# A change to a kernel

A Trainium2 kernel in raw Bass. Each change is traced through the code before it is run; then its result is given, and at the end why.

## The inputs

From the reference program:

~~~python
D_MODEL = 2048
BATCH = 1
SEQ = 256
DEPTH = 1
N_MEM = 256
EPS = 1e-6
DA_HEADS = 8
DA_QK_DIM = 64
DA_V_DIM = 2 * DA_QK_DIM
DA_ROT_DIM = DA_QK_DIM // 4
ROPE_THETA = 500000.0
Q_BLOCK = 128
RET_HEADS = 8
RET_QK_DIM = 64
RET_V_DIM = 128
RET_ROT_BASE = 10000.0
RET_CHUNK = 128
MEM_HEADS = 4
MEM_HEAD_DIM = 256
D_FF = 256 * (-(-(8 * D_MODEL) // (3 * 256)))
DA_Q_W = DA_HEADS * 2 * DA_QK_DIM
DA_K_W = DA_HEADS * 2 * DA_QK_DIM
DA_V_W = DA_HEADS * DA_V_DIM
RET_Q_W = RET_HEADS * RET_QK_DIM
RET_K_W = RET_HEADS * RET_QK_DIM
RET_V_W = RET_HEADS * RET_V_DIM
RET_G_W = RET_HEADS * RET_V_DIM
MEM_W = MEM_HEADS * MEM_HEAD_DIM
N_BRANCH = 3
GATE_W = N_BRANCH * D_MODEL
IN_SIZES = (DA_Q_W, DA_K_W, DA_V_W, RET_Q_W, RET_K_W, RET_V_W, RET_G_W, MEM_W, GATE_W)
IN_COLS = DA_Q_W + DA_K_W + DA_V_W + RET_Q_W + RET_K_W + RET_V_W + RET_G_W + MEM_W + GATE_W
kernel_name = 'hybrid_diffattn_retention_memxattn_swiglu'
_drawn_inputs = setup_inputs
def setup_inputs(seed: int = 0) -> dict:
    key = jax.random.key(seed)
    ks = jax.random.split(key, 32)
    f32 = jnp.float32
    def w(k, shape, fan_in):
        return jax.random.normal(k, shape, f32) * (fan_in ** -0.5)
    def gain(k, shape):
        return 1.0 + 0.02 * jax.random.normal(k, shape, f32)
    L, D = DEPTH, D_MODEL
    return {
        'x': jax.random.normal(ks[0], (BATCH, SEQ, D), f32),
        'mem': jax.random.normal(ks[1], (BATCH, N_MEM, D), f32),
        'positions': jnp.broadcast_to(jnp.arange(SEQ, dtype=jnp.int32)[None, :], (BATCH, SEQ)),
        'attn_norm_g': gain(ks[2], (L, D)),
        'w_in': w(ks[3], (L, D, IN_COLS), D),
        'da_q_norm_g': gain(ks[4], (L, DA_QK_DIM)),
        'da_k_norm_g': gain(ks[5], (L, DA_QK_DIM)),
        'da_lambda_q1': 0.1 * jax.random.normal(ks[6], (L, DA_QK_DIM), f32),
        'da_lambda_k1': 0.1 * jax.random.normal(ks[7], (L, DA_QK_DIM), f32),
        'da_lambda_q2': 0.1 * jax.random.normal(ks[8], (L, DA_QK_DIM), f32),
        'da_lambda_k2': 0.1 * jax.random.normal(ks[9], (L, DA_QK_DIM), f32),
        'da_subln_g': gain(ks[10], (L, DA_V_DIM)),
        'ret_norm_g': gain(ks[11], (L, RET_V_DIM)),
        'mem_norm_g': gain(ks[12], (L, D)),
        'w_mem_kv': w(ks[13], (L, D, 2 * MEM_W), D),
        'mem_q_norm_g': gain(ks[14], (L, MEM_HEAD_DIM)),
        'mem_k_norm_g': gain(ks[15], (L, MEM_HEAD_DIM)),
        'w_o_da': w(ks[16], (L, DA_V_W, D), DA_V_W),
        'w_o_ret': w(ks[17], (L, RET_V_W, D), RET_V_W),
        'w_o_mem': w(ks[18], (L, MEM_W, D), MEM_W),
        'w_out': w(ks[19], (L, D, D), D),
        'ffn_norm_g': gain(ks[20], (L, D)),
        'w_ffn_gate': w(ks[21], (L, D, D_FF), D),
        'w_ffn_up': w(ks[22], (L, D, D_FF), D),
        'w_ffn_down': w(ks[23], (L, D_FF, D), D_FF),
    }
def setup_inputs(seed=0):
    import zlib
    import numpy as np
    out = dict(_drawn_inputs(seed))
    spreads = {}
    factors = {'attn_norm_g': 2.802,
     'da_q_norm_g': 7.353,
     'da_k_norm_g': 6.263,
     'da_lambda_q1': 5.128,
     'da_lambda_k2': 8.0,
     'da_subln_g': 5.853,
     'ret_norm_g': 8.0,
     'mem_norm_g': 8.0,
     'mem_q_norm_g': 8.0,
     'mem_k_norm_g': 8.0,
     'ffn_norm_g': 4.287}
    for name, (base, spread) in spreads.items():
        noise = np.random.default_rng([zlib.crc32(name.encode()), seed]).standard_normal(out[name].shape)
        drawn = base * np.exp(spread * noise) if base else spread * noise
        out[name] = __import__('jax').numpy.asarray(drawn.astype(out[name].dtype))
    for name, factor in factors.items():
        out[name] = (out[name] * factor).astype(out[name].dtype)
    return out
~~~

## The kernel

This version passes the check below. Parts that the changes do not touch are left out, as marked.

~~~python
from contextlib import ExitStack
import numpy as np
import concourse.bass as bass
from concourse import mybir
F32 = mybir.dt.float32
F32R = mybir.dt.float32r
I32 = mybir.dt.int32
ALU = mybir.AluOpType
ACT = mybir.ActivationFunctionType
AX = mybir.AxisListType
P = 128
D = 2048
TB = 2
TOK = TB * P
NCOL = 512
KD = D // P
EPS = 1e-6
LAMBDA_INIT = 0.2
DA_H, DA_D, DA_V, DA_ROT = 8, 64, 128, 16
# ... lines 20 to 22 left out
D_FF = 5632
NF = D_FF // NCOL
DA_Q0, DA_K0, DA_V0 = 0, 1024, 2048
# ... lines 26 to 29 left out
G_KV, G_MQ, G_PROJ, G_MB, G_DB, G_RB, G_OUT, G_F0, G_F = 0, 32, 48, 144, 192, 240, 288, 320, 336
G_END = G_F + 24 * (NF - 1)
PAIRS = G_END + 8
U_KV, U_MQ, U_PROJ, U_MB, U_DB, U_RB, U_OUT, U_F0, U_F = 0, 2, 3, 9, 13, 17, 21, 23, 24
U_END = U_F + 3 * (NF - 1)
# ... lines 35 to 43 left out
def program(nc, x, mem, positions, attn_norm_g, w_in, da_q_norm_g, da_k_norm_g, da_lambda_q1, da_lambda_k1,
# ... lines 45 to 47 left out
    ds = bass.ds
    NROT = DA_ROT // 2 + RT_D // 2
    R1 = DA_ROT // 2
    with ExitStack() as ctx:
        def sb(name, shape, dt=F32):
            return ctx.enter_context(nc.sbuf_tensor(name, shape, dt))
        def sem(name):
            return ctx.enter_context(nc.semaphore(name))
# ... lines 56 to 58 left out
        hT_hi = sb("hT_hi", [P, KD, TOK], F32R)
        hT_lo = sb("hT_lo", [P, KD, TOK], F32R)
        oT_hi = sb("oT_hi", [P, KD, TOK], F32R)
        oT_lo = sb("oT_lo", [P, KD, TOK], F32R)
        proj = sb("proj", [P, TB, GATE0])
        kvm = sb("kvm", [P, TB, D])
        sq = sb("sq", [P, TB, 2, 256])
        qn = sb("qn", [P, TB, 2, 256])
# ... lines 67 to 71 left out
        g_da = sb("g_da", [P, 2, DA_D])
# ... lines 73 to 81 left out
        trig = sb("trig", [P, 2, TB, NROT])
# ... lines 83 to 85 left out
        rstd = sb("rstd", [P, 16])
# ... lines 87 to 102 left out
        tmp2 = pm_flat[:, 768:1280].rearrange("p (n c) -> p n c", n=4)
        dec = pm_flat[:, 768:1280].rearrange("p (j c) -> p j c", j=2)
        tanh_g = qn[:, :, :, P:2 * P]
# ... lines 106 to 109 left out
        g_rows = pm_flat[0:3 * KD, 768:768 + P]
        gt = proj[:, :, MQ0:MQ0 + NCOL]
        sg = proj[:, :, MQ0 + NCOL:MQ0 + 2 * NCOL]
        acc = [ctx.enter_context(nc.psum_tensor(f"acc{i}", [P, TB, NCOL], F32)) for i in range(2)]
        at = ctx.enter_context(nc.psum_tensor("at", [P, 4, 512], F32))
        loaded = [sem(f"loaded{i}") for i in range(RING)]
# ... lines 116 to 122 stand in the diff
        zeroed, masks = sem("zeroed"), sem("masks")
        gcol_ps, gcol_ok = sem("gcol_ps"), sem("gcol_ok")
        row_sq, row_sum, row_mean, row_root = sem("row_sq"), sem("row_sum"), sem("row_mean"), sem("row_root")
        row_half = sem("row_half")
        col_ps, col_hi, col_lo = sem("col_ps"), sem("col_hi"), sem("col_lo")
        setup_v, setup_a = sem("setup_v"), sem("setup_a")
        out_done = sem("out_done")
        def phase_sems(tag, names):
            return {n: sem(f"{tag}_{n}") for n in names}
        M = phase_sems("mem", "squared summed mean root normed turned copied scored maxed negmax exped recip "
                              "pT_ps pT ov onorm oT_ps hi lo".split())
        A = phase_sems("da", "squared summed mean root scaled gained rprod rot turned copied scored masked maxed negmax "
                             "exped recip lrecip second mixed pT_ps pT ov osq osum omean oroot onorm oT_ps hi lo".split())
        R = phase_sems("ret", "decays tanh rprod rot turned copied scored weighed ov osq osum omean oroot onorm gmul "
                              "gated oT_ps hi lo".split())
        merged = sem("merged")
        ff_ps, ff_hi, ff_lo = sem("ff_ps"), sem("ff_hi"), sem("ff_lo")
        block = ctx.enter_context(nc.Block())
        def tiles(w, row0, col0):
            return w[ds(row0, 2 * P), ds(col0, NCOL)].rearrange("(k p) n -> p k n", p=P)
# ... lines 143 to 145 left out
        def _(sp):
            def load(w, row0, col0, g, s):
                if not (isinstance(g, int) and g < RING):
                    sp.wait_ge(lo_done, g - RING + 1)
                sp.dma_start(raw[:, s % RING], tiles(w, row0, col0)).then_inc(loaded[s % RING], 16)
            def load_chunk(w, row0, col0, g, s, n=KD // 2):
                for k in range(n):
# ... lines 153 to 164 stand in the diff
            for k in range(4, 8):
                load(w_kv2, 2 * P * k, 0, k, k)
            for dst, src in ((g_da[:, 0], da_q_norm_g), (g_da[:, 1], da_k_norm_g), (g_mem[:, 0], mem_q_norm_g),
                             (g_mem[:, 1], mem_k_norm_g), (g_sub[:], da_subln_g), (g_ret[:], ret_norm_g),
                             (lam_in[:, 0, 0], da_lambda_q1), (lam_in[:, 0, 1], da_lambda_q2),
                             (lam_in[:, 1, 0], da_lambda_k1), (lam_in[:, 1, 1], da_lambda_k2), (sc[:], shape_consts)):
                const(dst, src[0].partition_broadcast(P), const_in)
            with nc.allow_non_contiguous_dma(reason="256 positions, once"):
                const(pos_i[:], positions[0].rearrange("(t p) -> p t", p=P), const_in)
            with sp.Fori(1, 4) as n:
                load_chunk(w_kv2, 0, n * NCOL, G_KV + n * 8, 0)
            with sp.Fori(0, 2) as n:
# ... lines 177 to 179 left out
            for gate, wo, g0 in ((GATE_MEM, w_o_mem, G_MB), (GATE_DA, w_o_da, G_DB), (GATE_RT, w_o_ret, G_RB)):
# ... lines 181 to 183 left out
                if gate == GATE_DA:
                    sp.wait_ge(A["lo"], 4)
                    for t in range(TB):
                        sp.dma_start(proj[:, t, 0:D], x[0, t * P:(t + 1) * P, :]).then_inc(x_again, 16)
# ... lines 188 to 199 left out
            for n in range(4):
                sp.wait_ge(acc_free[n % 2], U_END + n // 2 + 2)
                sp.dma_start(out[0].rearrange("(t p) n -> p t n", p=P)[:, :, n * NCOL:(n + 1) * NCOL],
                             proj[:, :, n * NCOL:(n + 1) * NCOL]).then_inc(out_done, 16)
            sp.wait_ge(out_done, 64)
        @block.gpsimd
        def _(pool):
# ... lines 207 to 223 left out
            def head_roots(ready, done, i, n):
                pool.wait_ge(ready, i + 1)
                nc.gpsimd.tensor_tensor(rstd[:, 0:n], ms[:, 0:n], minus_half[:, 0:n], ALU.pow).then_inc(done, 1)
# ... lines 227 to 237 left out
        def _(act):
            def high(g, s):
                act.wait_ge(loaded[s % RING], (g // RING + 2) * 16 if isinstance(g, int) else g * 4 + (32 - 4 * (s % RING)))
                act.wait_ge(pair_used, g + 1)
                act.activation(w_hi[:, s % RING], raw[:, s % RING], ACT.Copy).then_inc(hi_done, 1)
            def row_squares(k, ready, src, col0):
                for t in range(TB):
                    act.wait_ge(*ready(t))
                    if k == 1:
                        act.wait_ge(row_sq, t + 1)
                    act.activation(kvm[:, t, :], src[:, t, col0:col0 + D], ACT.Square,
                                   accum_out=row_ss[:, k, t:t + 1]).then_inc(row_sq, 1)
# ... lines 250 to 260 left out
            high_columns(0, range(2), oT_hi, lambda k: g_cols[:, k:k + 1])
            for s in range(RING):
                act.wait_ge(loaded[s], 16)
                act.activation(w_hi[:, s], raw[:, s], ACT.Copy).then_inc(hi_done, 1)
                high_columns(0, range(2 + 2 * s, 4 + 2 * s), oT_hi, lambda k: g_cols[:, k:k + 1])
            high_columns(0, range(10, KD), oT_hi, lambda k: g_cols[:, k:k + 1])
            def memory_kv(i, s):
                if s in (7, 15):
                    if s == 7:
                        act.wait_ge(row_root, 2)
                        act.wait_ge(row_sq, 4)
                    evacuate(i * 16 + (G_KV + s), s // 8, 0, kvm[:, :, ds(i * 1024 + (s // 8) * NCOL, NCOL)])
# ... lines 273 to 279 stand in the diff
                    high_columns(KD, range(2 * s - 16, 2 * s - 14), hT_hi, lambda k: g_cols[:, KD + k:KD + k + 1])
                memory_kv(0, s)
            with act.Fori(1, 2) as i:
# ... lines 283 to 285 left out
            act.activation(trig[:], ang, ACT.Sin).then_inc(setup_a, 1)
            act.activation(lam_e[:], lam_s[:], ACT.Exp).then_inc(setup_a, 1)
            act.wait_ge(row_root, 4)
            for s in range(16):
                if s in (7, 15):
                    c0 = MQ0 + (s // 8) * NCOL
                    evacuate(G_MQ + s, s // 8, 1, proj[:, :, c0:c0 + NCOL])
                high(G_MQ + s, s)
            def projections(i, s, i0):
                if s in (7, 15):
                    evacuate(i * 16 + (G_PROJ + 16 * i0 + s), s // 8, 1,
                             proj[:, :, ds(i * 1024 + (1024 * i0 + (s // 8) * NCOL), NCOL)])
                high(i * 16 + (G_PROJ + 16 * i0 + s), s)
            with act.Fori(0, MEM_H) as i:
                for s in range(16):
                    if s == 0:
                        act.activation(sq[:, :, 0, :], proj[:, :, ds(i * MEM_D + MQ0, MEM_D)], ACT.Square)
                        act.activation(sq[:, :, 1, :], kvm[:, :, ds(i * MEM_D, MEM_D)],
                                       ACT.Square).then_inc(M["squared"], 1)
# ... lines 305 to 317 left out
                                       ACT.Copy).then_inc(M["pT"], 1)
                    if s == 11:
                        act.wait_ge(M["oT_ps"], i + 1)
# ... lines 321 to 329 stand in the diff
                    act.wait_ge(acc_free[1], i + (u0 + 1))
                    act.wait_ge(row_half, 1)
# ... lines 332 to 341 stand in the diff
                        act.wait_ge(A["turned"], i + 1)
# ... lines 343 to 349 stand in the diff
                                e = act.activation(pm[:, b, c0:c1], at[:, b, c0:c1], ACT.Exp,
                                                   bias=nmx[:, b, t:t + 1], scale=DA_D ** -0.5,
                                                   accum_out=den[:, b, t:t + 1])
# ... lines 353 to 359 left out
                    if s == 9:
                        act.wait_ge(A["ov"], i + 1)
                        for j in range(2):
                            e = act.activation(sq[:, j, 0, :], at[:, 2 * j + 1, 0:256], ACT.Square)
                        e.then_inc(A["osq"], 1)
                    if s == 10 and not last:
                        act.wait_ge(A["osum"], i + 1)
                        diff_squares(i + 1)
                    if s == 11:
                        act.wait_ge(A["oT_ps"], i + 1)
# ... lines 370 to 376 stand in the diff
            with act.Fori(0, 4) as i:
                for s in range(12):
                    if s == 0:
                        for j in range(2):
                            e = act.activation(dec[:, j, 0:256], rel[:], ACT.Exp, scale=sc[:, ds(i * 2 + (NROT + j), 1)])
                        e.then_inc(R["decays"], 1)
                        act.activation(tanh_g, proj[:, :, ds(i * 256 + RT_G0, 256)].rearrange(
# ... lines 384 to 388 left out
                    if s == 7:
                        act.wait_ge(R["ov"], i + 1)
                        act.activation(sq[:, :, 0, :], at[:, 3, :].rearrange("p (a b) -> p a b", a=2),
                                       ACT.Square).then_inc(R["osq"], 1)
                    gate(i, s, G_DB, U_DB)
                    if s == 10:
                        act.wait_ge(R["oT_ps"], i + 1)
                        act.activation(oT_hi[:, ds(i * 2, 2), :], at[:, 0, :].rearrange("p (a b) -> p a b", a=2),
                                       ACT.Copy).then_inc(R["hi"], 1)
# ... lines 398 to 408 left out
            def residual_squares(n):
                act.wait_ge(acc_free[n % 2], U_OUT + n // 2 + 2)
                act.wait_ge(row_sq, 4 + 2 * n)
                for t in range(TB):
                    act.activation(kvm[:, t, 0:NCOL], proj[:, t, n * NCOL:(n + 1) * NCOL], ACT.Square,
                                   accum_out=x2_ss[:, t, n:n + 1]).then_inc(row_sq, 1)
            def residual_columns(n):
                high_columns(3 * KD, range(4 * n, 4 * n + 4), hT_hi, lambda k: g_cols[:, 2 * KD + k:2 * KD + k + 1])
            for s in range(32):
                if s == 1:
                    high_columns(2 * KD, range(12, KD), oT_hi, lambda k: 0.5, 8)
                if s >= 8 and s % 8 == 1:
                    residual_squares(s // 8 - 1)
                if s >= 8 and s % 8 == 2:
                    residual_columns(s // 8 - 1)
                high(G_OUT + s, s)
# ... lines 425 to 454 stand in the diff
        def _(v):
            def step(ins, s, value):
                ins.then_inc(s, 1)
                v.wait_ge(s, value)
            def low(g, s):
                v.wait_ge(hi_done, g + (RING + 1))
                v.tensor_tensor(w_lo[:, s % RING], raw[:, s % RING], w_hi[:, s % RING].bitcast(F32),
                                ALU.subtract).then_inc(lo_done, 1)
            def row_means(k):
                for t in range(TB):
                    v.wait_ge(row_sq, 2 * k + t + 1)
                    v.tensor_scalar(row_ms[:, k, t:t + 1], row_ss[:, k, t:t + 1], 1.0 / D, EPS, ALU.mult,
                                    ALU.add).then_inc(row_mean, 1)
            def low_columns(n0, ks, dst, hi, scale, shift=0):
                for k in ks:
                    v.wait_ge(col_hi, n0 + k + 1)
                    v.scalar_tensor_tensor(out=dst[:, (k + shift) % KD, :], in0=at[:, k % 4, 0:TOK], scalar=scale(k),
                                           in1=hi[:, (k + shift) % KD, :].bitcast(F32), op0=ALU.mult,
                                           op1=ALU.subtract).then_inc(col_lo, 1)
            def mean_squares(src, n, width, i, X, summed, mean):
                step(v.tensor_reduce(ss[:, 0:n], src, AX.X, ALU.add), X[summed], i + 1)
                v.tensor_scalar(ms[:, 0:n], ss[:, 0:n], 1.0 / width, EPS, ALU.mult, ALU.add).then_inc(X[mean], 1)
# ... lines 477 to 481 left out
            for s in range(RING):
                v.wait_ge(hi_done, s + 1)
                v.tensor_tensor(w_lo[:, s], raw[:, s], w_hi[:, s].bitcast(F32), ALU.subtract).then_inc(lo_done, 1)
# ... lines 485 to 515 left out
            v.tensor_reduce(lam_s[:], lam_pr[:], AX.X, ALU.add).then_inc(setup_v, 1)
# ... lines 517 to 522 left out
            v.tensor_scalar(half_rstd[:], row_rstd[:, 1, :], 0.5, None, ALU.mult).then_inc(row_half, 1)
            for s in range(16):
                low(G_MQ + s, s)
            with v.Fori(0, MEM_H) as i:
                for s in range(16):
                    if s == 0:
                        v.wait_ge(M["squared"], i + 1)
                        mean_squares(sq[:].rearrange("p t k d -> p (t k) d"), 4, MEM_D, i, M, "summed", "mean")
                        v.wait_ge(M["root"], i + 1)
# ... lines 532 to 538 left out
                    if s == 5:
# ... lines 540 to 542 left out
                        v.tensor_scalar(nmx[:, 0, :], mx[:, 0, :], -MEM_D ** -0.5, None,
                                        ALU.mult).then_inc(M["negmax"], 1)
                    if s == 6:
                        v.wait_ge(M["exped"], i + 1)
                        step(v.reciprocal(rden[:, 0, :], den[:, 0, :]), M["recip"], i + 1)
                    if s == 9:
                        v.wait_ge(M["ov"], i + 1)
                        for t in range(TB):
                            e = v.tensor_scalar(osb[:, t, :], at[:, 0, t * 256:(t + 1) * 256], rden[:, 0, t:t + 1],
                                                None, ALU.mult)
                        e.then_inc(M["onorm"], 1)
                    if s == 11:
                        v.wait_ge(M["hi"], i + 1)
# ... lines 556 to 564 stand in the diff
                    v.wait_ge(acc_free[0], i + (u0 + 2))
                    dst = kvm[:, :, ds(i * NCOL, NCOL)]
                    e = v.scalar_tensor_tensor(out=dst if first else gt, in0=sg, scalar=1.0, in1=acc[1][:],
                                               op0=ALU.add, op1=ALU.mult)
                    e.then_inc(acc_free[1], 1)
                    if not first:
# ... lines 571 to 606 stand in the diff
                                             ALU.add), A["masked"], i + 1)
                        v.tensor_reduce(mx[:, :, 0:1], at[:, :, 0:128], AX.X, ALU.max)
                        step(v.tensor_reduce(mx[:, :, 1:2], at[:, :, 128:384], AX.X, ALU.max), A["maxed"], i + 1)
                        v.tensor_scalar(nmx[:], mx[:], -DA_D ** -0.5, None, ALU.mult).then_inc(A["negmax"], 1)
                    if s == 6:
                        v.wait_ge(A["exped"], i + 1)
                        step(v.reciprocal(rden[:], den[:]), A["recip"], i + 1)
                        step(v.tensor_scalar(lrden[:], rden[:].rearrange("p (j m) t -> p j m t", m=2)[:, :, 1, :],
                                             neg_lam[:, 0:1], None, ALU.mult), A["lrecip"], i + 1)
# ... lines 616 to 627 left out
                    if s == 9:
                        v.wait_ge(A["osq"], i + 1)
                        mean_squares(sq[:, :, 0, :].rearrange("p j (t d) -> p j t d", t=2), 4, DA_V, i, A,
                                     "osum", "omean")
                        v.wait_ge(A["oroot"], i + 1)
                        for j in range(2):
                            for t in range(TB):
                                n = 2 * j + t
                                e = v.scalar_tensor_tensor(out=osb[:, j, t * P:(t + 1) * P],
                                                           in0=at[:, 2 * j + 1, t * P:(t + 1) * P],
                                                           scalar=rstd[:, n:n + 1], in1=g_sub[:], op0=ALU.mult,
# ... lines 639 to 652 stand in the diff
            with v.Fori(0, 4) as i:
                for s in range(12):
                    if s == 0:
                        H = RT_D // 2
                        for t in range(TB):
                            qk = proj[:, t, RT_Q0:RT_V0].rearrange("p (k c) -> p k c", k=2)[:, :, ds(i * 128, 128)]
                            qk = qk.rearrange("p k (j d) -> p k j d", j=2)
                            x1, x2 = qk[:, :, :, 0:H], qk[:, :, :, H:2 * H]
                            sin = trig[:, 0, t, R1:NROT].unsqueeze(1).unsqueeze(1).to_broadcast([P, 2, 2, H])
                            cos = trig[:, 1, t, R1:NROT].unsqueeze(1).unsqueeze(1).to_broadcast([P, 2, 2, H])
                            tv = tmp.rearrange("p n (k j d) -> p n k j d", k=2, j=2)
                            dst = qn[:, t, :, 0:128].rearrange("p k (j d) -> p k j d", j=2)
# ... lines 665 to 667 left out
                            step(v.tensor_tensor(tv[:, 3], x1, sin, ALU.mult), R["rprod"], i * 2 + (t + 1))
                            v.tensor_tensor(dst[:, :, :, 0:H], tv[:, 0], tv[:, 1], ALU.subtract)
                            step(v.tensor_tensor(dst[:, :, :, H:2 * H], tv[:, 2], tv[:, 3], ALU.add), R["rot"],
                                 i * 2 + (t + 1))
# ... lines 672 to 680 left out
                    if s == 7:
# ... lines 682 to 699 left out
                        v.tensor_tensor(o4, o4, tanh_g, ALU.mult).then_inc(R["gated"], 1)
                    if s == 10:
                        v.wait_ge(R["hi"], i + 1)
                        v.tensor_tensor(oT_lo[:, ds(i * 2, 2), :], at[:, 0, :].rearrange("p (a b) -> p a b", a=2),
                                        oT_hi[:, ds(i * 2, 2), :].bitcast(F32), ALU.subtract).then_inc(R["lo"], 1)
# ... lines 705 to 716 left out
            def residual(g, p, dst):
                v.wait_ge(pair_used, g + 1)
                v.tensor_tensor(dst, acc[p][:], dst, ALU.add).then_inc(acc_free[p], 1)
            v.wait_ge(x_again, 32)
            def residual_columns(n):
                low_columns(3 * KD, range(4 * n, 4 * n + 4), hT_lo, hT_hi,
                            lambda k: g_cols[:, 2 * KD + k:2 * KD + k + 1])
            for s in range(32):
                if s == 1:
                    low_columns(2 * KD, range(12, KD), oT_lo, oT_hi, lambda k: 0.5, 8)
                if s >= 8 and s % 8 == 2:
                    residual_columns(s // 8 - 1)
                if s % 8 == 7:
                    n = s // 8
                    residual(G_OUT + s, n % 2, proj[:, :, n * NCOL:(n + 1) * NCOL])
                low(G_OUT + s, s)
# ... lines 733 to 748 stand in the diff
                if s == 3:
                    v.wait_ge(row_sq, 4 + 8)
                    step(v.tensor_reduce(row_ss[:, 2, :], x2_ss[:], AX.X, ALU.add), row_sum, 1)
                    v.tensor_scalar(row_ms[:, 2, :], row_ss[:, 2, :], 1.0 / D, EPS, ALU.mult,
# ... lines 753 to 771 stand in the diff
                    residual(G_END + s, n % 2, proj[:, :, n * NCOL:(n + 1) * NCOL])
                if s < 4:
                    low(G_END + s, s)
        @block.tensor
        def _(pe):
            def pair(g, s, hi, lo, k0, p, first, last, col=None):
                pe.wait_ge(lo_done, g + 1)
                if col is not None:
# ... lines 780 to 788 left out
            def chunk_pair(g, s, hi, lo, k0, kk, nk, u, p, col=None):
                if kk == 0:
                    pe.wait_ge(acc_free[p], u + 1)
                e = pair(g, s, hi, lo, k0 + 2 * kk, p, kk == 0, kk == nk - 1, col)
                e.then_inc(pair_used, 1)
            def turn(out, src):
                return pe.transpose(out, src, ident[:])
            def turn_columns(n0, ks, src, c0):
                for k in ks:
                    if n0 + k >= 4:
                        pe.wait_ge(col_lo, n0 + k - 3)
                    for t in range(TB):
                        e = turn(at[:, k % 4, t * P:(t + 1) * P], src[:, t, c0 + k * P:c0 + (k + 1) * P])
                    e.then_inc(col_ps, 1)
            pe.wait_ge(rows_in, 16 * 3)
# ... lines 804 to 814 stand in the diff
                    for t in range(TB):
                        pe.wait_ge(x_in[t], 16)
                if s >= 7 and s < 15:
                    turn_columns(KD, range(2 * s - 14, 2 * s - 12), proj, D)
            with pe.Fori(1, 2) as i:
                for s in range(16):
                    chunk_pair(i * 16 + (G_KV + s), s, oT_hi, oT_lo, 0, s % 8, 8, i + U_KV, s // 8)
            pe.wait_ge(col_lo, 2 * KD)
            for s in range(16):
                chunk_pair(G_MQ + s, s, hT_hi, hT_lo, 0, s % 8, 8, U_MQ, s // 8)
            with pe.Fori(0, MEM_H) as i:
# ... lines 826 to 865 left out
            def gate_branch(i, s, g0, u0, k0, outputs, count):
                if s == 8:
                    pe.wait_ge(outputs, count)
                if s < 8:
                    chunk_pair(i * 12 + (g0 + s), s, hT_hi, hT_lo, 0, s, 8, i + u0, 0)
                else:
                    chunk_pair(i * 12 + (g0 + s), s, oT_hi, oT_lo, k0, s - 8, 4, i + u0, 1)
            with pe.Fori(0, 4) as i:
                for s in range(12):
                    gate_branch(i, s, G_MB, U_MB, 0, M["lo"], MEM_H)
                    if s == 1:
                        pe.wait_ge(A["rot"], i + 1)
                        for j in range(2):
                            for k in range(2):
                                for t in range(TB):
# ... lines 881 to 887 stand in the diff
                                row = slice(m * DA_D, (m + 1) * DA_D)
                                pe.matmul(at[:, 2 * j + m, 0:128], qkT[row, j, 0:128], qkT[row, j, 256:384],
                                          start=True, stop=True)
# ... lines 891 to 899 left out
                    if s == 8:
                        pe.wait_ge(A["pT"], i + 1)
                        for j in range(2):
                            v0 = proj[:, 0, ds(i * 256 + (DA_V0 + j * P), P)]
                            v1 = proj[:, 1, ds(i * 256 + (DA_V0 + j * P), P)]
                            pe.matmul(at[:, 2 * j + 1, 0:128], pT[:, j, 0:128], v0, start=True, stop=True)
# ... lines 906 to 912 stand in the diff
                                e = turn(at[:, 1, j * 256 + t * P:j * 256 + (t + 1) * P], osb[:, j, t * P:(t + 1) * P])
                        e.then_inc(A["oT_ps"], 1)
            with pe.Fori(0, 4) as i:
                for s in range(12):
                    gate_branch(i, s, G_DB, U_DB, 8, A["lo"], 4)
                    if s == 2:
                        pe.wait_ge(R["rot"], i * 2 + 2)
                        for k in range(2):
                            for t in range(TB):
                                e = turn(at[:, 0, k * 256 + t * P:k * 256 + (t + 1) * P], qn[:, t, k, 0:128])
# ... lines 923 to 945 left out
                            for t in range(TB):
                                e = turn(at[:, 0, j * 256 + t * P:j * 256 + (t + 1) * P], osb[:, t, j * P:(j + 1) * P])
                        e.then_inc(R["oT_ps"], 1)
# ... lines 949 to 957 stand in the diff
            for s in range(32):
                if s == 1:
                    pe.wait_ge(merged, 8)
                    turn_columns(2 * KD, range(12, KD), kvm, 0)
                chunk_pair(G_OUT + s, s, oT_hi, oT_lo, 8 - 16 * (s % 8 > 3), s % 8, 8, U_OUT + s // 16, (s // 8) % 2,
                           2 * KD + 2 * s + 2 if s < 8 else None)
                if s >= 8 and s % 8 == 0:
                    n = s // 8 - 1
                    pe.wait_ge(acc_free[n % 2], U_OUT + n // 2 + 2)
                    turn_columns(3 * KD, range(4 * n, 4 * n + 4), proj, 0)
            def turn_acts(drained):
                pe.wait_ge(acc_free[1], drained)
                for k in range(4):
                    for t in range(TB):
                        c0 = (k % 2) * 256 + t * P
                        e = turn(at[:, k // 2, c0:c0 + P], gt[:, t, k * P:(k + 1) * P])
                e.then_inc(ff_ps, 1)
            for s in range(16):
                chunk_pair(G_F0 + s, s, hT_hi, hT_lo, 0, s % 8, 8, U_F0, s // 8, 3 * KD + 2 * s + 2 if s < 8 else None)
# ... lines 977 to 998 stand in the diff
def kernel(**inputs):
    import concourse.bacc as _bacc
    from concourse.bass_utils import run_bass_kernel_spmd as _run
# ... lines 1002 to 1007 left out
    args.append(nc.dram_tensor("out_0", (1, TOK, D), F32, kind="ExternalOutput").ap())
# ... lines 1009 to 1011 left out
~~~

## The check

Each version is built for the chip and then run in the instruction-level simulator with its race detector on. The run must end, and the outputs must be finite and agree with the reference within bounds. A version can fail by a data race, a semaphore race, a deadlock, NaN or inf, wrong values, a read of memory that it has not written, or a refusal by the build. The simulator fills memory that was never written with NaN and refuses most reads of bytes that still belong to an earlier tile.

## Change 1, to the kernel above

~~~diff
--- before.py
+++ after.py
@@ -116,7 +116,7 @@
         hi_done, lo_done = sem("hi_done"), sem("lo_done")
         pair_used = sem("pair_used")
         acc_free = [sem(f"acc_free{i}") for i in range(2)]
-        mem_in, x_in = [sem(f"mem_in{i}") for i in range(2)], [sem(f"x_in{i}") for i in range(2)]
+        mem_in, x_in = [sem(f"mem_in{i}") for i in range(4)], [sem(f"x_in{i}") for i in range(2)]
         x_again = sem("x_again")
         const_in = sem("const_in")
         rows_in = sem("rows_in")
@@ -153,12 +153,11 @@
                     load(w, row0 + 2 * P * k, col0, g + k, s + k)
             def const(dst, src, done):
                 sp.dma_start(dst, src).then_inc(done, 16)
-            for t in range(TB):
-                sp.dma_start(proj[:, t, 0:D], mem[0, t * P:(t + 1) * P, :]).then_inc(mem_in[t], 16)
-                if t == 0:
-                    for k, g in enumerate((mem_norm_g, attn_norm_g, ffn_norm_g)):
-                        const(g_rows[k * KD:(k + 1) * KD, :], g[0].rearrange("(k p) -> k p", p=P), rows_in)
+            for k, g in enumerate((mem_norm_g, attn_norm_g, ffn_norm_g)):
+                const(g_rows[k * KD:(k + 1) * KD, :], g[0].rearrange("(k p) -> k p", p=P), rows_in)
             for k in range(4):
+                cols = slice(k * NCOL, (k + 1) * NCOL)
+                sp.dma_start(proj[:, :, cols], mem[0].rearrange("(t p) n -> p t n", p=P)[:, :, cols]).then_inc(mem_in[k], 16)
                 load(w_kv2, 2 * P * k, 0, k, k)
             for t in range(TB):
                 sp.dma_start(proj[:, t, D:2 * D], x[0, t * P:(t + 1) * P, :]).then_inc(x_in[t], 16)
@@ -273,7 +272,9 @@
                 high(i * 16 + (G_KV + s), s)
             for s in range(16):
                 if s == 2:
-                    row_squares(0, lambda t: (mem_in[t], 16), proj, 0)
+                    for k in range(3):
+                        act.wait_ge(mem_in[k], 16)
+                    row_squares(0, lambda t: (mem_in[3], 16), proj, 0)
                 if s == 5:
                     row_squares(1, lambda t: (x_in[t], 16), proj, D)
                 if s >= 8:
@@ -321,9 +322,14 @@
                         act.activation(oT_hi[:, ds(i * 2, 2), :], at[:, 1, :].rearrange("p (a b) -> p a b", a=2),
                                        ACT.Copy).then_inc(M["hi"], 1)
                     projections(i, s, 0)
-            with act.Fori(0, 2) as i:
-                for s in range(16):
-                    projections(i, s, 4)
+            def diff_squares(i):
+                act.activation(sq[:, :, 0, :], proj[:, :, ds(i * 256 + DA_Q0, 256)], ACT.Square)
+                act.activation(sq[:, :, 1, :], proj[:, :, ds(i * 256 + DA_K0, 256)],
+                               ACT.Square).then_inc(A["squared"], 1)
+            for n in range(32):
+                if n == 1:
+                    diff_squares(0)
+                projections(n // 16, n % 16, 4)
             def gate(i, s, g0, u0):
                 if s == 8:
                     act.wait_ge(pair_used, i * 12 + (g0 + 8))
@@ -332,10 +338,6 @@
                     for t in range(TB):
                         e = act.activation(sg[:, t], acc[0][:, t, :], ACT.Tanh, scale=half_rstd[:, t:t + 1])
                     e.then_inc(acc_free[0], 1)
-            def diff_squares(i):
-                act.activation(sq[:, :, 0, :], proj[:, :, ds(i * 256 + DA_Q0, 256)], ACT.Square)
-                act.activation(sq[:, :, 1, :], proj[:, :, ds(i * 256 + DA_K0, 256)],
-                               ACT.Square).then_inc(A["squared"], 1)
             def diff_attention(i, last):
                 for s in range(12):
                     if s == 2:
@@ -343,7 +345,7 @@
                         for j in range(2):
                             e = act.activation(qkT[:, j, :], at[:, 2 * j, :], ACT.Copy)
                         e.then_inc(A["copied"], 1)
-                    if s == 5:
+                    if s == 4:
                         act.wait_ge(A["negmax"], i + 1)
                         for b in range(4):
                             for t, (c0, c1) in enumerate(((0, 128), (128, 384))):
@@ -370,7 +372,6 @@
                         act.activation(oT_hi[:, ds(i * 2 + 8, 2), :], at[:, 1, :].rearrange("p (a b) -> p a b", a=2),
                                        ACT.Copy).then_inc(A["hi"], 1)
                     high(i * 12 + (G_MB + s), s)
-            diff_squares(0)
             with act.Fori(0, 3) as i:
                 diff_attention(i, False)
             diff_attention(3, True)
@@ -425,30 +426,35 @@
             residual_squares(3)
             def silu(g, u, f):
                 act.wait_ge(pair_used, g + 1)
-                if not isinstance(f, int):
+                if f is not None:
                     act.wait_ge(acc_free[1], u + 1)
                 for t in range(TB):
                     e = act.activation(sg[:, t], acc[0][:, t, :], ACT.Silu, scale=row_rstd[:, 2, t:t + 1])
                 e.then_inc(acc_free[0], 1)
-            def high_acts(f):
+            def high_acts(f, dst):
                 act.wait_ge(ff_ps, f)
-                act.activation(oT_hi[:, 0:4, :], at[:, 0:2, :].rearrange("p b (a c) -> p (b a) c", a=2),
+                act.activation(dst[:, 0:4, :], at[:, 0:2, :].rearrange("p b (a c) -> p (b a) c", a=2),
                                ACT.Copy).then_inc(ff_hi, 1)
             for s in range(16):
                 if s == 1:
                     residual_columns(3)
                 if s == 8:
                     act.wait_ge(row_root, 6)
-                    silu(G_F0 + 7, U_F0, 0)
+                    silu(G_F0 + 7, U_F0, None)
                 high(G_F0 + s, s)
-            with act.Fori(1, NF) as f:
+            def feed_forward(f, s):
+                if s == 3:
+                    high_acts(f, oT_hi)
+                if s == 8:
+                    silu(f * 24 + (G_F - 24 + 7), f * 3 + (U_F - 3), f)
+                high(f * 24 + (G_F - 24 + s), s)
+            with act.Fori(1, NF - 1) as f:
                 for s in range(24):
-                    if s == 3:
-                        high_acts(f)
-                    if s == 8:
-                        silu(f * 24 + (G_F - 24 + 7), f * 3 + (U_F - 3), f)
-                    high(f * 24 + (G_F - 24 + s), s)
-            high_acts(NF)
+                    feed_forward(f, s)
+            for s in range(24):
+                if s == 19:
+                    high_acts(NF, hT_hi)
+                feed_forward(NF - 1, s)
             for s in range(4):
                 high(G_END + s, s)
         @block.vector
@@ -556,9 +562,43 @@
                         v.tensor_tensor(oT_lo[:, ds(i * 2, 2), :], at[:, 1, :].rearrange("p (a b) -> p a b", a=2),
                                         oT_hi[:, ds(i * 2, 2), :].bitcast(F32), ALU.subtract).then_inc(M["lo"], 1)
                     low(i * 16 + (G_PROJ + s), s)
-            with v.Fori(0, 2) as i:
-                for s in range(16):
-                    low(i * 16 + (G_PROJ + 64 + s), s)
+            def diff_means(i):
+                v.wait_ge(A["squared"], i + 1)
+                mean_squares(sq[:].rearrange("p t k (m d) -> p (t k m) d", d=DA_D), 16, DA_D, i, A,
+                             "summed", "mean")
+            def diff_normalise(i):
+                v.wait_ge(A["root"], i + 1)
+                r = rstd[:].rearrange("p (t k m) -> p t k m", t=2, k=2)
+                for k, c0 in enumerate((DA_Q0, DA_K0)):
+                    e = v.tensor_tensor(qn[:, :, k, :].rearrange("p t (m d) -> p t m d", d=DA_D),
+                                        proj[:, :, ds(i * 256 + c0, 256)].rearrange("p t (m d) -> p t m d", d=DA_D),
+                                        r[:, :, k, :].unsqueeze(3).to_broadcast([P, 2, 4, DA_D]), ALU.mult)
+                step(e, A["scaled"], i + 1)
+                for k in range(2):
+                    q = qn[:, :, k, :].rearrange("p t (m d) -> p t m d", d=DA_D)
+                    e = v.tensor_tensor(q, q, g_da[:, k, :].unsqueeze(1).unsqueeze(1).to_broadcast([P, 2, 4, DA_D]),
+                                        ALU.mult)
+                step(e, A["gained"], i + 1)
+            def diff_rotate(i):
+                q = qn[:].rearrange("p t k (m d) -> p t (k m) d", d=DA_D)
+                sin = trig[:, 0, :, 0:R1].unsqueeze(2).to_broadcast([P, 2, 8, R1])
+                cos = trig[:, 1, :, 0:R1].unsqueeze(2).to_broadcast([P, 2, 8, R1])
+                tv = tmp2.rearrange("p n (t m d) -> p n t m d", t=2, m=8)
+                x1, x2 = q[:, :, :, 0:R1], q[:, :, :, R1:2 * R1]
+                v.tensor_tensor(tv[:, 0], x1, cos, ALU.mult)
+                v.tensor_tensor(tv[:, 1], x2, sin, ALU.mult)
+                v.tensor_tensor(tv[:, 2], x2, cos, ALU.mult)
+                step(v.tensor_tensor(tv[:, 3], x1, sin, ALU.mult), A["rprod"], i + 1)
+                v.tensor_tensor(x1, tv[:, 0], tv[:, 1], ALU.subtract)
+                v.tensor_tensor(x2, tv[:, 2], tv[:, 3], ALU.add).then_inc(A["rot"], 1)
+            for n in range(32):
+                if n == 2:
+                    diff_means(0)
+                if n == 4:
+                    diff_normalise(0)
+                if n == 5:
+                    diff_rotate(0)
+                low(G_PROJ + 64 + n, n)
             def gated(i, s, g0, u0, first, n0):
                 if s == 11:
                     v.wait_ge(pair_used, i * 12 + (g0 + 12))
@@ -571,36 +611,9 @@
                         v.wait_ge(acc_free[1], i + (u0 + 2))
                         v.tensor_tensor(dst, dst, gt, ALU.add).then_inc(merged, 1)
                         v.wait_ge(merged, i + (n0 + 1))
-            def diff_prepare(i):
-                v.wait_ge(A["squared"], i + 1)
-                mean_squares(sq[:].rearrange("p t k (m d) -> p (t k m) d", d=DA_D), 16, DA_D, i, A,
-                             "summed", "mean")
-                v.wait_ge(A["root"], i + 1)
-                r = rstd[:].rearrange("p (t k m) -> p t k m", t=2, k=2)
-                for k, c0 in enumerate((DA_Q0, DA_K0)):
-                    e = v.tensor_tensor(qn[:, :, k, :].rearrange("p t (m d) -> p t m d", d=DA_D),
-                                        proj[:, :, ds(i * 256 + c0, 256)].rearrange("p t (m d) -> p t m d", d=DA_D),
-                                        r[:, :, k, :].unsqueeze(3).to_broadcast([P, 2, 4, DA_D]), ALU.mult)
-                step(e, A["scaled"], i + 1)
-                for k in range(2):
-                    q = qn[:, :, k, :].rearrange("p t (m d) -> p t m d", d=DA_D)
-                    e = v.tensor_tensor(q, q, g_da[:, k, :].unsqueeze(1).unsqueeze(1).to_broadcast([P, 2, 4, DA_D]),
-                                        ALU.mult)
-                step(e, A["gained"], i + 1)
-                q = qn[:].rearrange("p t k (m d) -> p t (k m) d", d=DA_D)
-                sin = trig[:, 0, :, 0:R1].unsqueeze(2).to_broadcast([P, 2, 8, R1])
-                cos = trig[:, 1, :, 0:R1].unsqueeze(2).to_broadcast([P, 2, 8, R1])
-                tv = tmp2.rearrange("p n (t m d) -> p n t m d", t=2, m=8)
-                x1, x2 = q[:, :, :, 0:R1], q[:, :, :, R1:2 * R1]
-                v.tensor_tensor(tv[:, 0], x1, cos, ALU.mult)
-                v.tensor_tensor(tv[:, 1], x2, sin, ALU.mult)
-                v.tensor_tensor(tv[:, 2], x2, cos, ALU.mult)
-                step(v.tensor_tensor(tv[:, 3], x1, sin, ALU.mult), A["rprod"], i + 1)
-                v.tensor_tensor(x1, tv[:, 0], tv[:, 1], ALU.subtract)
-                v.tensor_tensor(x2, tv[:, 2], tv[:, 3], ALU.add).then_inc(A["rot"], 1)
             def diff_attention(i, last):
                 for s in range(12):
-                    if s == 4:
+                    if s == 3:
                         v.wait_ge(A["scored"], i + 1)
                         sd = at[:].rearrange("p b (h c) -> p b h c", h=2)[:, :, :, 0:P]
                         step(v.tensor_tensor(sd, sd, mask[:].unsqueeze(1).unsqueeze(1).to_broadcast([P, 4, 2, P]),
@@ -639,14 +652,15 @@
                                                            op1=ALU.mult)
                         e.then_inc(A["onorm"], 1)
                     if s == 10 and not last:
-                        diff_prepare(i + 1)
+                        diff_means(i + 1)
+                        diff_normalise(i + 1)
+                        diff_rotate(i + 1)
                     if s == 11:
                         v.wait_ge(A["hi"], i + 1)
                         v.tensor_tensor(oT_lo[:, ds(i * 2 + 8, 2), :], at[:, 1, :].rearrange("p (a b) -> p a b", a=2),
                                         oT_hi[:, ds(i * 2 + 8, 2), :].bitcast(F32), ALU.subtract).then_inc(A["lo"], 1)
                     gated(i, s, G_MB, U_MB, True, 0)
                     low(i * 12 + (G_MB + s), s)
-            diff_prepare(0)
             with v.Fori(0, 3) as i:
                 diff_attention(i, False)
             diff_attention(3, True)
@@ -733,16 +747,16 @@
             def activations(g, u, f):
                 v.wait_ge(pair_used, g + 1)
                 v.wait_ge(acc_free[0], u + 2)
-                if not isinstance(f, int):
+                if f is not None:
                     v.wait_ge(ff_ps, f)
                 for t in range(TB):
                     e = v.scalar_tensor_tensor(out=gt[:, t], in0=acc[1][:, t, :], scalar=row_rstd[:, 2, t:t + 1],
                                                in1=sg[:, t], op0=ALU.mult, op1=ALU.mult)
                 e.then_inc(acc_free[1], 1)
-            def low_acts(f):
+            def low_acts(f, dst, hi):
                 v.wait_ge(ff_hi, f)
-                v.tensor_tensor(oT_lo[:, 0:4, :], at[:, 0:2, :].rearrange("p b (a c) -> p (b a) c", a=2),
-                                oT_hi[:, 0:4, :].bitcast(F32), ALU.subtract).then_inc(ff_lo, 1)
+                v.tensor_tensor(dst[:, 0:4, :], at[:, 0:2, :].rearrange("p b (a c) -> p (b a) c", a=2),
+                                hi[:, 0:4, :].bitcast(F32), ALU.subtract).then_inc(ff_lo, 1)
             for s in range(16):
                 if s == 1:
                     residual_columns(3)
@@ -753,19 +767,24 @@
                                     ALU.add).then_inc(row_mean, 1)
                 if s == 15:
                     v.wait_ge(row_root, 6)
-                    activations(G_F0 + s, U_F0, 0)
+                    activations(G_F0 + s, U_F0, None)
                 low(G_F0 + s, s)
-            with v.Fori(1, NF) as f:
+            def feed_forward(f, s):
+                if s == 3:
+                    low_acts(f, oT_lo, oT_hi)
+                if s == 15:
+                    activations(f * 24 + (G_F - 24 + s), f * 3 + (U_F - 3), f)
+                if s in (17, 19, 21, 23):
+                    n = (s - 17) // 2
+                    residual(f * 24 + (G_F - 24 + s), n % 2, proj[:, :, n * NCOL:(n + 1) * NCOL])
+                low(f * 24 + (G_F - 24 + s), s)
+            with v.Fori(1, NF - 1) as f:
                 for s in range(24):
-                    if s == 3:
-                        low_acts(f)
-                    if s == 15:
-                        activations(f * 24 + (G_F - 24 + s), f * 3 + (U_F - 3), f)
-                    if s in (17, 19, 21, 23):
-                        n = (s - 17) // 2
-                        residual(f * 24 + (G_F - 24 + s), n % 2, proj[:, :, n * NCOL:(n + 1) * NCOL])
-                    low(f * 24 + (G_F - 24 + s), s)
-            low_acts(NF)
+                    feed_forward(f, s)
+            for s in range(24):
+                if s == 19:
+                    low_acts(NF, hT_lo, hT_hi)
+                feed_forward(NF - 1, s)
             for s in range(8):
                 if s % 2 == 1:
                     n = s // 2
@@ -804,11 +823,11 @@
             pe.wait_ge(masks, 3)
             pe.transpose(at[:, 3, 0:3 * KD], g_rows, ident[0:3 * KD, 0:3 * KD]).then_inc(gcol_ps, 1)
             pe.wait_ge(gcol_ok, 1)
-            for t in range(TB):
-                pe.wait_ge(mem_in[t], 16)
+            pe.wait_ge(mem_in[0], 16)
             turn_columns(0, range(4), proj, 0)
             for s in range(16):
                 if s in (0, 1, 2):
+                    pe.wait_ge(mem_in[s + 1], 16)
                     turn_columns(0, range(4 * s + 4, 4 * s + 8), proj, 0)
                 chunk_pair(G_KV + s, s, oT_hi, oT_lo, 0, s % 8, 8, U_KV, s // 8, 2 * s + 2 if s < 8 else None)
                 if s == 7:
@@ -881,7 +900,7 @@
                                     e = turn(at[:, 2 * j, k * 256 + t * P:k * 256 + (t + 1) * P],
                                              qn[:, t, k, j * P:(j + 1) * P])
                         e.then_inc(A["turned"], 1)
-                    if s == 3:
+                    if s == 2:
                         pe.wait_ge(A["copied"], i + 1)
                         for j in range(2):
                             for m in range(2):
@@ -906,7 +925,7 @@
                             pe.matmul(at[:, 2 * j + 1, 128:256], pT[:, j, 128:256], v0, start=True, stop=False)
                             e = pe.matmul(at[:, 2 * j + 1, 128:256], pT[:, j, 256:384], v1, start=False, stop=True)
                         e.then_inc(A["ov"], 1)
-                    if s == 10:
+                    if s == 11:
                         pe.wait_ge(A["onorm"], i + 1)
                         for j in range(2):
                             for t in range(TB):
@@ -949,9 +968,10 @@
             with pe.Fori(0, 3) as i:
                 for s in range(12):
                     gate_branch(i, s, G_RB, U_RB, 0, R["lo"], 4)
-            pe.wait_ge(merged, 7)
             for s in range(12):
                 gate_branch(3, s, G_RB, U_RB, 0, R["lo"], 4)
+                if s == 0:
+                    pe.wait_ge(merged, 7)
                 if s < 4:
                     turn_columns(2 * KD, range(2 * s, 2 * s + 2), kvm, 0)
             turn_columns(2 * KD, range(8, 12), kvm, 0)
@@ -977,22 +997,27 @@
                 if s == 0:
                     pe.wait_ge(acc_free[1], U_F0 + 1)
                     turn_columns(3 * KD, range(12, KD), proj, 0)
-            with pe.Fori(1, NF) as f:
+            def feed_forward(f, s):
+                g, u = f * 24 + (G_F - 24 + s), f * 3 + (U_F - 3)
+                if s < 16:
+                    chunk_pair(g, s, hT_hi, hT_lo, 0, s % 8, 8, u, s // 8)
+                else:
+                    if s == 16:
+                        pe.wait_ge(ff_lo, f)
+                    n = (s - 16) // 2
+                    chunk_pair(g, s, oT_hi, oT_lo, 0, s % 2, 2, u + (1 + n // 2), n % 2)
+                if s == 2:
+                    turn_acts(f * 3 + (U_F - 2))
+            with pe.Fori(1, NF - 1) as f:
                 for s in range(24):
-                    g, u = f * 24 + (G_F - 24 + s), f * 3 + (U_F - 3)
-                    if s < 16:
-                        chunk_pair(g, s, hT_hi, hT_lo, 0, s % 8, 8, u, s // 8)
-                    else:
-                        if s == 16:
-                            pe.wait_ge(ff_lo, f)
-                        n = (s - 16) // 2
-                        chunk_pair(g, s, oT_hi, oT_lo, 0, s % 2, 2, u + (1 + n // 2), n % 2)
-                    if s == 2:
-                        turn_acts(f * 3 + (U_F - 2))
-            turn_acts(U_END - 1)
+                    feed_forward(f, s)
+            for s in range(24):
+                feed_forward(NF - 1, s)
+                if s == 17:
+                    turn_acts(U_END - 1)
             pe.wait_ge(ff_lo, NF)
             for s in range(8):
-                chunk_pair(G_END + s, s, oT_hi, oT_lo, 0, s % 2, 2, U_END + s // 4, (s // 2) % 2)
+                chunk_pair(G_END + s, s, hT_hi, hT_lo, 0, s % 2, 2, U_END + s // 4, (s // 2) % 2)
 _INS = ['x', 'mem', 'positions', 'attn_norm_g', 'w_in', 'da_q_norm_g', 'da_k_norm_g', 'da_lambda_q1', 'da_lambda_k1',
         'da_lambda_q2', 'da_lambda_k2', 'da_subln_g', 'ret_norm_g', 'mem_norm_g', 'w_mem_kv', 'mem_q_norm_g',
         'mem_k_norm_g', 'w_o_da', 'w_o_ret', 'w_o_mem', 'w_out', 'ffn_norm_g', 'w_ffn_gate', 'w_ffn_up', 'w_ffn_down']
~~~

### Trace

1. The diff, in order.
 - `mem_in` grows to four semaphores.
 - SP sends `g_rows` first, then `mem` in four column blocks of `proj[:, :, cols]`, each before a weight load.
 - ACT `row_squares(0, ...)` waits on `mem_in[0..3]`.
 - ACT unrolls the last 32 projection slots and runs `diff_squares(0)` at n=1.
 - ACT exponentials of diff attention move from s=5 to 4.
 - ACT `silu`, `high_acts` and the last feed-forward trip: the final activations go to `hT_hi`.
 - V unrolls the same 32 slots, with `diff_means/normalise/rotate` at n=2, 4, 5. The masking block moves from s=4 to 3.
 - V `low_acts` writes `hT_lo` at the end.
 - PE: `mem_in` waits per block; score matmuls from s=3 to 2; output turn from s=10 to 11; `merged` wait one pair later; last feed-forward trip peeled; final pairs read `hT_*`.

2. Ring arithmetic. RING is on a left-out line. The non-integer wait `g * 4 + (32 - 4 * (s % RING))` must equal `(g // RING + 2) * 16`, which gives RING = 4, and `for k in range(4)` followed by `range(4, 8)` agrees. The four first lows give `lo_done`=4, and `low(0)` gives 5, so after `low(g)` the count is g+5. `pair` waits `pe.wait_ge(lo_done, g + 1)`, so pair G needs `low(G-4)`.

3. Memory load. PE waits `mem_in[0]` and turns columns 0..511 of both t; at s=0,1,2 it waits `mem_in[s + 1]` and turns columns 512(s+1) onward. Each block carries its own semaphore with 16, so no two transfers share a count. ACT waits on all four before squaring columns 0..2047. SP waits on nothing in these lines, because the loads have g<4. The DMA is [128, 2, 512] on both sides, with partitions in dim 0. Closed.

4. Unrolled projections. g = 112+n, and the slot is (n%16)%4 = n%4 = g%4. The integer branch of `high` at n=0 waits (28+2)*16 = 480, and the old form gives 448+32 = 480. `low(G_PROJ + 64 + n, n)` uses the same slots. These agree.

5. Does `diff_squares(0)` at n=1 read finished columns? It reads `proj` columns 0..255 and 1024..1279, evacuated in memory trips i=0 and i=1. PE's later pairs waited on `acc_free` from those evacuations, and ACT waits on PE afterwards. V's own last read of `sq` is in memory trip 3, before the outputs ACT waits for through `M["oT_ps"]`. V at n=2 waits `A["squared"]`≥1, which ACT posts with no wait of its own, then n=4 waits `A["root"]`. `tmp2` shares `pm_flat`; V passed `M["hi"]`=4 first, and that follows PE's reads of the memory weights. No hazard appears here.

6. Diff attention, progress. PE s=2 waits `A["copied"]` from ACT s=2, which waits `A["turned"]` from PE s=1, which waits `A["rot"]` from V s=10 of the previous trip. V s=3 waits `scored`; ACT s=4 waits `negmax`. PE s=11 waits `onorm` from V s=9; ACT s=11 waits `oT_ps`; V s=11 waits `A["hi"]`. Pair 11 needs only the low of step 7. No cycle forms.

7. Diff attention, PSUM bank 1. At s=11 of trip i, V reads it: `v.tensor_tensor(oT_lo[...], at[:, 1, :]..., ...).then_inc(A["lo"], 1)`. In trip i+1, PE writes `pe.matmul(at[:, 2 * j + m, 0:128], ...)`, which for j=0, m=1 is bank 1, now at s=2. What orders the write after the read?
 - The pair at s=2. For trip 1, G = G_MB+14 = 158, waiting `lo_done`≥159. That is reached by `low(154)`, step 10 of trip 0. V runs the `oT_lo` subtraction at step 11, after `low(154)`. Under the old s=3, G=159 waits 160, reached by `low(155)` at step 11, which follows the subtraction in V's strict queue. The move loses exactly that one slot.
 - `A["copied"]`≥2 comes from ACT s=2, behind `A["turned"]`≥2, behind `A["rot"]`≥2, which V posts at step 10. That is before step 11.
 - ACT's own queue: its bank-1 copy posts `A["hi"]` at s=11, which releases V's read, and ACT does not wait for V to finish. `high` at steps 0 and 1 waits `pair_used` and `loaded`.
 - The `loaded` behind step 1's `high` comes from an SP load of pair g+4 that waits `lo_done`≥g+1, which is the low of step 9.
 - `acc_free[0]` at PE s=0 was raised by ACT's Tanh at s=8 of the previous trip. `acc_free[1]`, raised by V at s=11 after the read, is awaited by PE only at s=8.
 - `A["lo"]` is awaited on printed lines only by SP and by the next branch, with count 4.

8. Could the left-out PE lines 891-899 close it? They follow the first matmul line in the text, which for j=0, m=0 writes bank 0; the printed lines of the s=2 block run from `wait_ge(A["copied"], ...)` straight to the matmuls. So a wait there comes too late unless it stands in the loop body, which is not likely. The race holds for trips 1, 2 and 3.

9. Do the other moves within the trip add to this? The turns at s=1 write banks 0 and 2, which V does not read at s=11. The moved output turn at s=11 brings V's read later still, since `A["hi"]` now follows PE's step 11. This narrows the gap: after that turn PE has only pairs 0, 1 and 2 and the s=1 turns before the score matmuls. The Trainium skill's PSUM page says that TensorE writing and VectorE accessing one bank in one quadrant together raises a collision, so the hazard covers the whole bank, while columns 0..127 overlap outright.

10. Feed-forward tail. `turn_acts(U_END - 1)` waits `acc_free[1]`≥53. For f=10, u=51 and `activations` brings the count to 53. ACT `high_acts(NF, hT_hi)` waits `ff_ps`=11, posted after PE's pair 17, so PE's reads of `hT_*` in pairs 0..15 are behind. V's `hT_lo` write waits `ff_hi`. PE waits `ff_lo`≥NF before the last pairs. `oT_*` stays intact for pairs 18..23. The `merged` wait still precedes the first `turn_columns` of `kvm`. Nothing fails here.

11. Weighing. Every count and every wait chain traced ends, so a hang is not expected, and no unwritten bytes are read. The fault found is step 7: in trips 1 to 3, PE's score matmul at s=2 writes PSUM bank 1 with nothing ordering it after VectorE's `oT_lo` read from step 11 of the previous trip. A happens-before detector should report it whatever the timing. The forecast is a data race.

Verdict before the run: it fails with a data race (chance of passing: 7 in 100).

### Result

The version failed with a data race.

~~~text
PsumBankConflict: PSUM bank conflict (core 0): PE WRITE(at) and the earlier DVE READ(at) both use PSUM bank 5, partitions 0-31, and nothing orders them: the earlier instruction is DVE instruction #310 and engine PE is only synchronized with DVE instructions through #309.
Prior Instruction I-3264 : DVE TensorTensor out=[dt.float32r@oT_lo_set:R[DVE_tmp_3275][[4096, 128], [1, 512]]] in=[dt.float32@at_set+512:[[2048, 128], [1, 512]], dt.float32@oT_hi_set:R[DVE_tmp_3273][[4096, 128], [1, 512]]] op=AluOpType.subtract  update:S[da_lo]++1
Current Instruction I-5375 :  PE Matmult out=[dt.float32@at_set+512:[[2048, 128], [1, 128]]] in=[dt.float32@sq_set+65792:[[1024, 64], [1, 128]], dt.float32@sq_set+65536:[[1024, 64], [1, 128]]] start_tensor_calc=True stop_tensor_calc=True tile_size=(64, 128) tile_position=(64, 0) 
~~~

## Trying a fix

Step 7 found this fault: `at_set+512` is bank 1 of `at`, the chip's bank 5; DVE #310 is the `oT_lo` subtraction, and PE knows only through #309. A repair must make the score matmuls wait for the previous trip's `A["lo"]`.

~~~diff
--- before.py
+++ after.py
@@ -903,4 +903,5 @@
                     if s == 2:
                         pe.wait_ge(A["copied"], i + 1)
+                        pe.wait_ge(A["lo"], i)
                         for j in range(2):
                             for m in range(2):
~~~

After trip i-1, `A["lo"]` stands at i, so the wait orders every score matmul behind the read. Trip 0 waits for zero and passes at once. The next increment needs `A["hi"]`, hence PE's step 11, so it cannot precede this wait, and no cycle forms: the previous subtraction needs nothing from PE's new trip. The risks are a zero-valued register wait and a later fault on left-out lines that the first report hid; neither weighs much. Chance of passing: 86 in 100.

The patched version passed the check.

The pass confirms that `pe.wait_ge(A["lo"], i)` cures the race with a real order; it was not run on a chip. Zero in trip 0 worked too. The wait gives up the overlap of all the score matmuls, not only bank 1's, with the previous read, and keeps every moved block. The "must" in the try is too strong: `e.then_inc(acc_free[1], 1)` at VectorE's s=11 also follows the read, so a wait on its count would order the matmuls too.

## Why change 1 failed

Conflicting accesses of two engines to one PSUM bank have to be ordered, as the message demands. Before the change, pair 159 did this through `low(155)`, which follows the subtraction. The Trainium skill's PSUM page says that the overlap raises `PSUM_COLLISION` and that the colliding reader mostly gets wrong data. A chip is exposed whenever they overlap; whether they would was not run.

The trace in hindsight. Step 7 decided it: pair 158 waits for 159, met by `low(154)`, one instruction short of the `oT_lo` read, and the message confirms that gap. Step 8 was right that the left-out lines 891-899 do not close it: the message says that nothing orders the two.

Step 5 rests partly on left-out lines of the memory phase. It discusses VectorE's reads of `sq` alone, while the message places the matmul operands, `qkT` in the code, at `sq_set`, so PE reads that storage too in diff attention. The patched version keeps the early `diff_squares(0)`, the unrolled slots, the memory loads, the s=11 turn and the feed-forward tail, and its pass shows no fault reported on the matters of steps 3 to 6 and 10.

To carry over. When a PSUM access moves earlier in a software pipeline, recount which producer step its ring wait actually reaches, and check that the previous trip's accesses to that bank by another engine lie at or before that step on that engine's queue, or are ordered by some other wait.
